# A change to a kernel

A Trainium2 kernel in Tile. Each change is traced through the code before it is run; then its result is given, and at the end why.

## The inputs

From the reference program:

~~~python
D_MODEL = 1024
BATCH = 1
SEQ = 512
DEPTH = 1
N_MEM = 256
M_HEADS = 4
M_HEAD_DIM = 128
M_WIDTH = M_HEADS * M_HEAD_DIM
M_CONV = 4
M_CHUNK = 64
A_HEADS = 8
A_NOPE = 64
A_ROPE = 32
A_QK = A_NOPE + A_ROPE
A_VDIM = 64
A_WIDTH = A_HEADS * A_VDIM
A_Q_RANK = 256
A_KV_RANK = 128
ROPE_THETA = 10000.0
Q_BLOCK = 128
X_HEADS = 4
X_HEAD_DIM = D_MODEL // X_HEADS
N_EXPERTS = 32
TOP_K = 4
D_EXPERT = D_MODEL
SWIGLU_ALPHA = 1.702
SWIGLU_LIMIT = 7.0
MOE_BLOCK = 128
DN_ALPHA = (2.0 * DEPTH) ** 0.25
DN_BETA = (8.0 * DEPTH) ** -0.25
EPS = 1e-5
IN_SPLITS = (A_Q_RANK, A_KV_RANK, A_ROPE, M_WIDTH, M_WIDTH, M_WIDTH, M_HEADS, M_HEADS, D_MODEL, D_MODEL)
IN_OFFSETS = tuple(int(v) for v in np.cumsum(IN_SPLITS)[:-1])
D_IN = int(sum(IN_SPLITS))
kernel_name = 'hybrid_mlstm_mla_gated_moe_deepnorm'
~~~

The reference program's inputs, by name, type and shape:

~~~text
x: float32 [1, 512, 1024]
mem: float32 [1, 256, 1024]
positions: int32 [1, 512]
w_in: float32 [1, 1024, 4008]
b_igate: float32 [1, 4]
b_fgate: float32 [1, 4]
conv_w: float32 [1, 4, 512]
conv_b: float32 [1, 512]
w_mq: float32 [1, 4, 128, 128]
w_mk: float32 [1, 4, 128, 128]
g_mhead: float32 [1, 512]
w_mskip: float32 [1, 512]
g_qlat: float32 [1, 256]
g_kvlat: float32 [1, 128]
w_uq: float32 [1, 256, 768]
w_ukv: float32 [1, 128, 1024]
w_br_m: float32 [1, 512, 1024]
w_br_a: float32 [1, 512, 1024]
w_mix_out: float32 [1, 1024, 1024]
ln1_g: float32 [1, 1024]
ln1_b: float32 [1, 1024]
w_cq: float32 [1, 1024, 1024]
w_ckv: float32 [1, 1024, 2048]
w_co: float32 [1, 1024, 1024]
ln2_g: float32 [1, 1024]
ln2_b: float32 [1, 1024]
w_router: float32 [1, 1024, 32]
b_router: float32 [1, 32]
w_gu: float32 [1, 32, 1024, 2048]
b_gu: float32 [1, 32, 2048]
w_dn: float32 [1, 32, 1024, 1024]
b_dn: float32 [1, 32, 1024]
ln3_g: float32 [1, 1024]
ln3_b: float32 [1, 1024]
~~~

## The kernel

This version passes the check below. Parts that the changes do not touch are left out, as marked.

~~~python
import math
from contextlib import ExitStack
import numpy as np
import concourse.bass as bass
import concourse.tile as tile
from concourse import mybir
from concourse.bass import ts, ds
F32 = mybir.dt.float32
F32R = mybir.dt.float32r
BF = mybir.dt.bfloat16
I32 = mybir.dt.int32
U32 = mybir.dt.uint32
AF = mybir.ActivationFunctionType
OP = mybir.AluOpType
# ... lines 15 to 19 left out
NONE = 8192
CAP = 192
# ... lines 22 to 92 left out
def half(t, n):
    return t[n] if isinstance(t, list) else t[:, ts(n, 512)]
class Trunk:
# ... lines 96 to 98 left out
        self.nlo, self.pool_share = 0, ()
# ... lines 100 to 106 left out
    def split(self, hi, lo, src, lo_eng=None):
        nc = self.nc
        return nc.scalar.copy(hi, src).ins, (lo_eng or nc.vector).tensor_sub(lo, src, hi.bitcast(F32)).ins
    def weight(self, src, shape, raw=None):
        if raw is None:
            raw = self.fetch(src, shape)
        p = self.turn("w")
        hi = p.tile([128] + shape, F32R, name="whi", tag="whi")
        lo = p.tile([128] + shape, F32R, name="wlo", tag="wlo")
        e = self.lo_engine()
        self.split(hi, lo, raw, e)
        return hi, lo
    def weight_small(self, src, shape):
        raw = self.t2("wraw2", shape)
        self.nc.sync.dma_start(raw, src)
        hi, lo = self.rt("ws", "wh2", shape), self.rt("ws", "wl2", shape)
        self.split(hi, lo, raw)
# ... lines 124 to 128 left out
    def ps(self, name, tag="c", dt=F32, shape=(512,)):
        return self.psum.tile([128] + list(shape), dt, name=name, tag=tag, bufs={"tp": 2, "f": 2, "c": 4, "ga": 2, "gb": 2, "y": 2}[tag])
    def mm3(self, out, w, x, start, stop):
        mm = self.nc.tensor.matmul
        mm(out, w[0], x[0], start=start, stop=False)
        mm(out, w[0], x[1], start=False, stop=False)
        mm(out, w[1], x[0], start=False, stop=stop)
    def rstd(self, dst, var, scale=1.0):
        nc = self.nc
        nc.scalar.activation(dst, var, AF.Ln, bias=self.eps[:dst.shape[0]], scale=scale)
        nc.scalar.activation(dst, dst, AF.Exp, scale=-0.5)
    def rstd_col(self, dst, var):
        nc = self.nc
        nc.gpsimd.tensor_scalar(dst, var, EPS, None, op0=OP.add)
        nc.gpsimd.tensor_tensor(dst, dst, self.mhalf, op=OP.pow)
    def rings(self, kind, *pools):
        seq = sorted((i / n, j) for j, (p, n) in enumerate(pools) for i in range(n))
        self.ring[kind] = [[pools[j][0] for _, j in seq], 0]
    def turn(self, kind):
        r = self.ring[kind]
        r[1] += 1
        return r[0][(r[1] - 1) % len(r[0])]
    def fetch(self, src, shape):
        raw = self.turn("r").tile([128] + shape, F32, name="raw", tag="raw")
        self.nc.sync.dma_start(raw, src)
# ... lines 154 to 160 stand in the diff
        nc.gpsimd.dma_start(self.cols, a["cols"])
        self.eps = p.tile([128, 1], F32, name="eps")
        nc.vector.memset(self.eps, EPS)
        self.mhalf = p.tile([128, 1], F32, name="mhalf")
        nc.gpsimd.memset(self.mhalf, -0.5)
        ij = p.tile([128, 128], F32, name="ij")
        nc.gpsimd.iota(ij, pattern=[[1, 128]], base=0, channel_multiplier=-1, allow_small_or_imprecise_dtypes=True)
        self.ident = p.tile([128, 128], F32, name="ident")
        nc.vector.tensor_scalar(self.ident, ij, 0.0, None, op0=OP.is_equal)
        self.identr = p.tile([128, 128], F32R, name="identr")
        nc.vector.tensor_scalar(self.identr, ij, 0.0, None, op0=OP.is_equal)
# ... lines 172 to 174 left out
        nc.vector.tensor_scalar(self.onesr, ij, 0.0, 1.0, op0=OP.mult, op1=OP.add)
        self.cen = p.tile([128, 128], F32, name="cen")
        nc.vector.tensor_scalar(self.cen, self.ident, 1.0 / 128, None, op0=OP.subtract)
# ... lines 178 to 180 left out
    def load_xT(self):
        nc, a = self.nc, self.a
        self.xT = []
        p = self.turn("w")
        raw = self.turn("r").tile([128, 8, 128], F32, name="raw", tag="raw")
        wh, wl = [p.tile([128, 8, 128], F32R, name=n, tag=n) for n in ("whi", "wlo")]
        self.w0 = wh, wl
        for k in range(8):
            if k % self.W0 == 0:
                c = slice(k, k + self.W0)
                nc.sync.dma_start(raw[:, c], a["wt"][0][:, c])
            xr = self.t2("xraw")
            nc.sync.dma_start(xr, a["xT"][k * 128:(k + 1) * 128, :])
            if k % self.W0 == 0:
                self.split(wh[:, c], wl[:, c], raw[:, c])
            hi, lo = self.rt("xT", "xTh"), self.rt("xT", "xTl")
            self.split(hi, lo, xr)
            self.xT.append((hi, lo))
    def proj_tile(self, i, name):
        w = self.weight(self.a["wt"][i], [8, 128]) if i else self.w0
# ... lines 201 to 220 left out
    def small_tile(self):
# ... lines 222 to 245 left out
        pp = [self.rows.tile([128, 768], F32, name=f"pp{i}", tag="row") for i in range(2)]
# ... lines 247 to 274 left out
        self.sel = p.tile([36, 4, 128], F32, name="sel")
        nc.gpsimd.memset(self.sel, 1.0)
        for r in (0, 32):
            t = self.sel[r:r + 4]
            nc.gpsimd.affine_select(t, t, pattern=[[1, 4], [0, 128]], compare_op=OP.is_equal, fill=0.0,
                                    base=0, channel_multiplier=-1)
# ... lines 281 to 316 left out
    def mlstm_head(self, h):
# ... lines 318 to 337 left out
        for j in range(4):
# ... lines 339 to 346 left out
            nc.gpsimd.affine_select(dt[:, :128], dt[:, :128], pattern=[[1, 128]], compare_op=OP.is_ge, fill=0.0,
                                    base=0, channel_multiplier=-1)
# ... lines 349 to 400 left out
        for tiles, c0, n in (((5, 6), 28, 256), ((7,), 30, 128)):
# ... lines 402 to 446 left out
    def mla_pair(self, g):
# ... lines 448 to 454 left out
        for par in range(2):
# ... lines 456 to 474 left out
            for b in range(4):
# ... lines 476 to 483 left out
                pt = self.ps("pt", "tp")
                for kb in range(b + 1):
                    nc.tensor.transpose(pt[:, ts(kb, 128)], p[:, ts(kb, 128)], self.ident)
                src = pt.rearrange("p (k q) -> p k q", q=128)
# ... lines 488 to 510 left out
        for _ in range(self.FILL[at]):
# ... lines 512 to 547 left out
    def project_tok(self, lhs, wsrc, place, bank="c", mid=lambda: None):
        ws = []
        for k in range(8):
# ... lines 551 to 554 left out
            raw = self.fetch(wsrc[k], [1024])
# ... lines 556 to 574 left out
    def layer_norm(self, z, out, gb, add=None):
# ... lines 576 to 588 left out
    def transpose_tok(self, x, b, xT):
        nc = self.nc
        for g in range(2):
            pt = self.ps("pt", "tp")
# ... lines 593 to 597 left out
    def mixer(self):
# ... lines 599 to 603 left out
        with ExitStack() as es:
            E = es.enter_context
            self.pA = E(tc.tile_pool(name="pA", bufs=1, side="right"))
            self.rows = E(tc.tile_pool(name="rows", bufs=2, side="right"))
            self.pg = E(tc.tile_pool(name="pg", bufs=1, side="right"))
# ... lines 609 to 636 left out
    def memory_early(self):
# ... lines 638 to 643 left out
        for k in range(4):
            raw = self.t2("mraw", [2, 256])
# ... lines 646 to 658 left out
    def memory_kv(self):
        nc, tc, a = self.nc, self.tc, self.a
        memT = []
        for k in range(4):
            raw = self.t2("mraw", [2, 256])
# ... lines 664 to 668 left out
        for i in range(4):
            raw = self.t2("kraw", [2, 256])
# ... lines 671 to 688 left out
    def cross(self, K, V):
        nc, tc, a = self.nc, self.tc, self.a
        oT = []
        for h in range(4):
            q = []
            for i in range(2):
                w = self.weight(a["wcq"][2 * h + i], [8, 128])
                o = self.ps("cq", "f")
                for t in range(2):
                    c = ts(t, 256)
                    for k in range(8):
                        self.mm3(o[:, c], (w[0][:, k], w[1][:, k]), (self.x1T[k][0][:, c], self.x1T[k][1][:, c]), k == 0, k == 7)
                hi, lo = self.rt("cq", "cqh"), self.rt("cq", "cql")
                self.split(hi, lo, o)
                q.append((hi, lo))
            pT = [(self.rt("cq", "cph"), self.rt("cq", "cpl")) for _ in range(2)]
            for b in range(4):
                s = self.ps("cs")
                for i in range(2):
                    self.mm3(s[:, :256], (q[i][0][:, ts(b, 128)], q[i][1][:, ts(b, 128)]), K[2 * h + i], i == 0, i == 1)
                p = self.softmax(s, 256, 1.0 / 16)
                pt = self.ps("cpt", "tp")
                for j in range(2):
                    nc.tensor.transpose(pt[:, ts(j, 128)], p[:, ts(j, 128)], self.ident)
                for j in range(2):
                    self.split(pT[j][0][:, ts(b, 128)], pT[j][1][:, ts(b, 128)], pt[:, ts(j, 128)])
            for i in range(2):
                o = self.ps("co")
                n, c = divmod(2 * h + i, 4)
                for j in range(2):
                    v = V[j, n]
                    self.mm3(o, (v[0][:, ts(c, 128)], v[1][:, ts(c, 128)]), pT[j], j == 0, j == 1)
                hi, lo = self.rt("mix", "oh"), self.rt("mix", "ol")
                self.split(hi, lo, o)
                oT.append((hi, lo))
        return oT
    def dense(self):
        nc, tc, a = self.nc, self.tc, self.a
        with ExitStack() as es:
            E = es.enter_context
            self.base = E(tc.tile_pool(name="base", bufs=1, side="right"))
            self.pt2 = E(tc.tile_pool(name="t2", bufs=8, side="right"))
            self.tags(self.base, xT=16)
            self.tags(self.pt2, t2=8)
            self.mixer()
# ... lines 734 to 739 stand in the diff
            self.mix = [self.gated(m) for m in range(8)]
            gb = self.gains("ln1")
            x1d = self.dram.tile([512, 1024], F32, name="x1d")
            self.x1T = [(self.rt("xT", "x1h"), self.rt("xT", "x1l")) for _ in range(8)]
            def xtile(src, b):
                t = self.pb.tile([128, 1024], F32, name="x1", tag="x1", bufs=2)
                nc.gpsimd.dma_start(t, src[ts(b, 128), :])
                return t
            def residual(t, po):
                for n in range(2):
                    nc.vector.scalar_tensor_tensor(half(t, n), half(t, n), ALPHA, po[n], op0=OP.mult, op1=OP.add)
            done = []
            def turn():
                while done:
                    self.transpose_tok(*done.pop(0), self.x1T)
            for b, po in self.project_tok(self.mix, a["wmix"], [None] * 3 + ["y"] * 4 + ["t2"], mid=turn):
# ... lines 756 to 759 left out
                done.append((t, b))
            turn()
            kv = self.memory_kv()
            oT = self.cross(*kv)
            gb = self.gains("ln2")
            self.router_init()
            def finish():
                while done:
                    b, t = done.pop(0)
# ... lines 769 to 775 stand in the diff
                for n in range(2):
                    nc.gpsimd.dma_start(t[n], x1d[ts(b, 128), ts(n, 512)])
                residual(t, po)
                self.layer_norm(t, t, gb)
                for n in range(2):
# ... lines 781 to 787 stand in the diff
        nc.gpsimd.dma_start(self.wr, a["wr"])
        self.br = p.tile([128, 32], F32, name="br")
        nc.gpsimd.dma_start(self.br, a["br"].to_broadcast([128, 32]))
        self.io32 = p.tile([128, 32], F32, name="io32")
        nc.gpsimd.iota(self.io32, pattern=[[1, 32]], base=0, channel_multiplier=0, allow_small_or_imprecise_dtypes=True)
        io = self.t2("placesf", [CAP])
        nc.gpsimd.iota(io, pattern=[[1, CAP]], base=1, channel_multiplier=0, allow_small_or_imprecise_dtypes=True)
        self.places = p.tile([128, CAP], BF, name="places")
        nc.vector.tensor_copy(self.places, io)
        self.tri = p.tile([128, 128], BF, name="tri")
        nc.vector.tensor_scalar(self.tri, self.ij, 0.0, None, op0=OP.is_gt)
        self.onesb = p.tile([128, 128], BF, name="onesb")
        nc.vector.memset(self.onesb, 1.0)
        self.M = p.tile([128, 4, 32], BF, name="M")
        self.pm = p.tile([128, 4, 32], F32, name="pm")
        self.VT = p.tile([128, 4, 32, 8], BF, name="VT")
        self.G = p.tile([128, 4, 32], F32, name="G")
# ... lines 805 to 819 stand in the diff
        for g in range(2):
            pt = self.ps("pt", "tp")
            for j in range(4):
                nc.tensor.transpose(pt[:, ts(j, 128)], half(x2, g)[:, ts(j, 128)], self.ident)
            nc.scalar.copy(xt[g].rearrange("p k t -> p (k t)"), pt)
        o = self.ps("lg", "tp")
# ... lines 826 to 829 left out
        mx = st.tile([128, 8], F32, name="mx", tag="mx")
        nc.vector.max(mx, lg[:, 0])
        ix = st.tile([128, 8], U32, name="ix", tag="ix")
        nc.vector.max_index(ix, mx, lg[:, 0])
        ixf = st.tile([128, 4], F32, name="ixf", tag="ixf")
        nc.vector.tensor_copy(ixf, ix[:, :4])
        eq = st.tile([128, 32, 4], F32, name="eq", tag="eq", bufs=2)
        nc.vector.tensor_tensor(eq, self.io32[:, :, None].to_broadcast([128, 32, 4]),
                                ixf[:, None, :].to_broadcast([128, 32, 4]), op=OP.is_equal)
        M = self.M[:, b]
        with nc.allow_low_precision(reason="0 or 1"):
            nc.vector.reduce_sum(M, eq, axis=AX.X)
        pp = self.ps("pp", "tp")
# ... lines 843 to 845 left out
        nc.vector.scalar_tensor_tensor(self.pm[:, b], pp[:, :32], 1.0, M, op0=OP.add, op1=OP.mult)
        g = st.tile([128, 8], F32, name="g", tag="g")
        nc.vector.tensor_scalar(g[:, 4:5], mx[:, 0:1], -1.0, None, op0=OP.mult)
        nc.scalar.activation(g[:, 0:4], mx[:, 0:4], AF.Exp, bias=g[:, 4:5], accum_out=g[:, 5:6])
        nc.scalar.activation(lg[:, 1], lg[:, 0], AF.Exp, bias=g[:, 4:5])
        nc.vector.reciprocal(g[:, 6:7], g[:, 5:6])
        nc.vector.scalar_tensor_tensor(self.G[:, b], lg[:, 1], g[:, 6:7], M, op0=OP.mult, op1=OP.mult)
        self.gate_parts(self.VT[:, b, :, 2:5], self.G[:, b], 32)
# ... lines 854 to 860 left out
    def router_end(self):
        nc, p = self.nc, self.route
        pc = self.ps("pc", "tp")
        for b in range(4):
            nc.tensor.matmul(pc[:, :32], self.onesb, self.M[:, b], start=b == 0, stop=b == 3)
        self.countf = p.tile([128, 32], F32, name="countf")
        nc.vector.tensor_copy(self.countf, pc[:, :32])
        self.count = p.tile([1, 32], I32, name="count")
        nc.vector.tensor_copy(self.count, pc[0:1, :32])
        self.most = p.tile([1, 1], I32, name="most")
        m = p.tile([1, 1], F32, name="mostf")
        nc.vector.reduce_max(m, pc[0:1, :32], axis=AX.X)
        nc.vector.tensor_copy(self.most, m)
    def one_hots(self, e, pool):
        oh = pool.tile([128, 4, CAP], BF, name="oh", tag="oh", bufs=1)
        for b in range(4):
            self.nc.gpsimd.tensor_scalar(oh[:, b], self.places, self.pm[:, b, e:e + 1], None, op0=OP.is_equal)
        return oh
# ... lines 879 to 903 stand in the diff
            self.bdn = self.weight_32(a["bdn"])
        pt = self.ps("pgt", "tp")
        nc.tensor.transpose(pt[:32, :128], self.G[:, b], self.ident)
        gh, gl = self.rt("cq", "gth", [128]), self.rt("cq", "gtl", [128])
        self.split(gh[:32], gl[:32], pt[:32, :128])
        for n in range(2):
            o = self.ps("pbd", "f")
            self.mm3(o, (gh[:32], gl[:32]), (self.bdn[n][0][:32], self.bdn[n][1][:32]), True, True)
            nc.vector.scalar_tensor_tensor(half(x2, n), half(x2, n), ALPHA, o, op0=OP.mult, op1=OP.add)
            nc.sync.dma_start(self.based[ts(b, 128), ts(n, 512)], half(x2, n))
    def weight_32(self, src):
        res = []
        for n in range(2):
            raw = self.t2("bdnraw")
            self.nc.gpsimd.dma_start(raw[:32], src[:, ts(n, 512)])
            hi, lo = self.rt("cq", "bdnh"), self.rt("cq", "bdnl")
            self.split(hi[:32], lo[:32], raw[:32])
            res.append((hi, lo))
        return res
    def x_tiles(self, xg, x=None, part=(0, 1)):
        nc = self.nc
        x = x or self.mx.tile([128, 8, 2, 128], F32R, name="xe", tag="xe", bufs=self.XB)
        for g in part:
            self.turn4(x[:, 4 * g:4 * g + 4], xg[:, ts(g, 512)], "xt")
        return x
    def turn4(self, out, src, name):
        pt = self.ps(name, "tp")
        for j in range(4):
            self.nc.tensor.transpose(pt[:, ts(j, 128)], src[:, ts(j, 128)], self.ident)
        self.split(out[:, :, 0], out[:, :, 1], pt.rearrange("p (k t) -> p k t", t=128))
    def swiglu(self, pg, pl, g, l):
        nc = self.nc
        nc.vector.tensor_scalar(g, pg, 7.0, None, op0=OP.min)
        a = nc.scalar.activation(g, g, AF.Gelu_apprx_sigmoid)
# ... lines 938 to 974 stand in the diff
        r = slice(64 * half, 64 * half + 64)
        for j in range(n):
            nc.tensor.transpose(pt[:, ts(j, 64)], src[:, ts(j, 128)], self.ident[r, r])
        v = pt[:, :n * 64].rearrange("p (k t) -> p k t", t=64)
        self.split(out[:, :, 0:64], out[:, :, 64:128], v)
    def fold(self, t, p):
        self.nc.scalar.copy(t, p[64:128])
        self.nc.vector.tensor_add(t, t, p[0:64])
    def more_swiglu(self, p, l, i):
        g = self.mx.tile([128, 512], F32, name="mg", tag="mg", bufs=self.SB["mg"])[64 * i:64 * i + 64]
        for t, q in ((g, p[0]), (l, p[1])):
            self.fold(t, q)
        self.swiglu(g, l, g, l)
    def more_down(self, p, route):
        nc = self.nc
        y = self.mx.tile([128, 1024], F32, name="ysb", tag="ysb", bufs=self.YB)[:64]
        for n in range(2):
# ... lines 992 to 1007 stand in the diff
        self.more = m = {"x": p.tile([128, 8, 128], F32R, name="mrx", bufs=1),
                         "h": [p.tile([128, 4, 128], F32R, name=f"mrh{i}", bufs=1) for i in range(2)],
                         "xg": p.tile([64, 1024], F32, name="mrxg", bufs=1)}
        nc.gpsimd.memset(m["xg"], 0.0)
        order = [(x, part, k) for e in range(33) for x, parts in ((e, (0, 1)), (e - 1, (2,))) if 0 <= x < 32
                 for part in parts for k in range(8)]
        start = {key[:2]: i for i, key in enumerate(order) if key[2] == 0}
        raws, ready_w = {}, {}
        self.nfetch = self.nsplit = 0
        def fetch_to(cnt):
            while self.nfetch < min(cnt, len(order)):
                e, part, k = key = order[self.nfetch]
# ... lines 1020 to 1059 stand in the diff
            split_to(self.at + self.lead.pop(0))
        def weights(e, part):
            return lambda k: ready_w[e, part, k]
        def routing(e):
            route[e] = self.route_expert(e, self.mx, self.oh, self.SL)
# ... lines 1065 to 1126 stand in the diff
        rv = nc.values_load(self.most[0:1, 0:1], min_val=0, max_val=512)
        with tc.If(rv > CAP):
            big = p.tile([128, 4, 4, 32], F32, name="ovb", tag="hx", bufs=self.HB)
            s = p.tile([128, 16, 32], F32, name="ovs", tag="hx", bufs=self.HB)
            block, place, t, pos = [big[:, i] for i in range(4)]
            ext, first, last, c = s[:, 0], s[:, 1], s[:, 2], s[:, 3]
            pp = [s[:, 4 + 2 * i:6 + 2 * i].rearrange("p a b -> p (a b)") for i in range(2)]
            nc.vector.tensor_scalar(ext, self.countf, float(CAP), None, op0=OP.is_gt)
            for lim in (CAP + 128.0, CAP + 256.0):
# ... lines 1136 to 1145 left out
            nc.vector.tensor_copy(last, pp[k][:, 32:])
            nc.vector.tensor_sub(first, last, ext)
            nc.vector.tensor_scalar(pos, self.pm, 1.0, None, op0=OP.subtract)
            nc.vector.tensor_scalar(block, pos, float(CAP), None, op0=OP.is_ge)
            nc.vector.tensor_scalar(place, pos, CAP + 128.0, None, op0=OP.is_ge)
            nc.vector.tensor_scalar(t, pos, CAP + 256.0, None, op0=OP.is_ge)
            nc.vector.tensor_add(place, place, t)
            nc.vector.tensor_add(t, place, block)
            nc.vector.scalar_tensor_tensor(place, place, -128.0, pos, op0=OP.mult, op1=OP.add)
            nc.vector.tensor_scalar(place, place, 1.0 - CAP, None, op0=OP.add)
            nc.vector.tensor_add(t, t, first[:, None, :].to_broadcast([128, 4, 32]))
            nc.vector.tensor_mul(block, block, t)
            n = s[:, 8, 0:1]
            nc.vector.tensor_copy(n, last[:, 31:32])
            ni = p.tile([1, 1], I32, name="ovn", tag="ixx", bufs=5)
            nc.vector.tensor_copy(ni, n[0:1])
            total = nc.values_load(ni[0:1, 0:1], min_val=0, max_val=15)
# ... lines 1163 to 1167 left out
                w = self.wraw.tile([128, 1024], F32, name="raw", tag="raw")
                nc.sync.dma_start(w, src.rearrange("o p n -> (o p) n"))
                return w
            def turn(src, out):
                pt = self.ps("ot", "tp")
                for j in range(4):
                    nc.tensor.transpose(pt[:, ts(j, 128)], src[:, ts(j, 128)], self.ident)
                nc.vector.tensor_copy(out.rearrange("p k t -> p (k t)"), pt)
            with tc.For_i(0, total, 1):
                nc.vector.tensor_scalar(ctr, ctr, 1.0, None, op0=OP.add)
                r = s[:, 9]
                nc.vector.tensor_scalar(t, block, ctr, None, op0=OP.is_equal)
                for i, src in enumerate((place, self.G)):
                    nc.vector.tensor_mul(pos, t, src)
                    nc.vector.reduce_sum(r[:, 4 * i:4 * i + 4], pos, axis=AX.X)
                vt = p.tile([128, 4, 8], BF, name="ovt", tag="ovt", bufs=1)
                nc.vector.tensor_copy(vt, self.VT[:, :, 0, :])
                self.gate_parts(vt[:, :, 2:5], r[:, 4:8], 4)
                nc.vector.tensor_scalar(c, first, ctr, None, op0=OP.is_lt)
                nc.vector.tensor_scalar(ext, last, ctr, None, op0=OP.is_ge)
                nc.vector.tensor_mul(c, c, ext)
                nc.vector.tensor_mul(c, c, self.io32)
                nc.vector.reduce_sum(s[:, 8, 2:3], c, axis=AX.X)
                ei = p.tile([1, 1], I32, name="ove", tag="ixx", bufs=5)
                nc.vector.tensor_copy(ei, s[0:1, 8, 2:3])
                reg = nc.sync.value_load(ei[0:1, 0:1], min_val=0, max_val=31)
                o = self.ps("osl", "tp")
                oh = p.tile([128, 4, CAP], BF, name="ooh", tag="oh", bufs=1)
                for b in range(4):
                    nc.gpsimd.tensor_scalar(oh[:, b, :128], self.places[:, :128], r[:, b:b + 1], None, op0=OP.is_equal)
                    nc.tensor.matmul(o[:, 0:8], oh[:, b, :128], vt[:, b, :], start=b == 0, stop=b == 3)
                ix, gate = self.slot(o[:, 0:8], p, "m")
                self.gather(self.xg, ix)
                xh = p.tile([128, 2, 8, 128], F32, name="oxh", tag="xe", bufs=self.XB)
                x, h = xh[:, 0], xh[:, 1]
                for g in range(2):
                    turn(self.xg[:, ts(g, 512)], x[:, 4 * g:4 * g + 4])
                for half in range(2):
                    ps = [self.ps("ogu", "ga") for _ in range(2)]
                    for n in range(2):
                        bg = p.tile([1, 512], F32, name="obg", tag="ml", bufs=self.SB["ml"])
                        cc = half * 1024 + n * 512
                        nc.sync.dma_start(bg, a["bgu"][ds(reg, 1), cc:cc + 512])
                        nc.tensor.matmul(ps[n], ones, bg, start=True, stop=False)
                    for k in range(8):
# ... lines 1213 to 1219 stand in the diff
                    for n in range(2):
                        nc.tensor.matmul(py[n], h[:, k], w[:, ts(n, 512)], start=k == 0, stop=k == 7)
                y = p.tile([128, 1024], F32, name="oy", tag="ysb", bufs=self.YB)
                for n in range(2):
                    nc.scalar.mul(y[:, ts(n, 512)], py[n], gate)
                self.scatter(y, ix)
    def finish(self):
        nc, tc, a = self.nc, self.tc, self.a
        with tc.tile_pool(name="fin", bufs=1, reuse_waits="tile") as p:
            self.pb = p
            out = [p.tile([128, 1024], F32, name="fo", tag="fo", bufs=4) for _ in range(4)]
            gb = self.gains("ln3", nc.sync)
            for b in range(4):
                z = p.tile([128, 1024], F32, name="fz", tag="fz", bufs=4)
                nc.sync.dma_start(z, self.based[ts(b, 128), :])
# ... lines 1235 to 1239 left out
    def build(self):
        nc, tc, a = self.nc, self.tc, self.a
        with ExitStack() as es:
            E = es.enter_context
            self.const = E(tc.tile_pool(name="const", bufs=1))
            self.pst = E(tc.tile_pool(name="pst", bufs=4))
            self.dram = E(tc.tile_pool(name="dram", bufs=1, space=bass.MemoryType.DRAM))
            self.x2d = self.dram.tile([512, 1024], F32, name="x2d")
            self.based = self.dram.tile([512, 1024], F32, name="based")
            self.constants()
            with ExitStack() as e2:
# ... lines 1251 to 1256 left out
                with tc.tile_pool(name="psum", bufs=6, space=PSUM) as self.psum:
                    self.dense()
                wraw2 = E2(tc.tile_pool(name="wraw2", bufs=self.NRAW, side="right", reuse_waits="tile"))
                whl2 = E2(tc.tile_pool(name="whl2", bufs=self.NHL, side="right", reuse_waits="tile"))
                self.mx = E2(tc.tile_pool(name="mx", bufs=2, side="right", reuse_waits="tile"))
                self.rings("r", (wraw2, self.NRAW), (wraw, 3))
                self.rings("w", (whl, 3), (whl2, self.NHL))
                with tc.tile_pool(name="psum2", bufs=2, space=PSUM, reuse_waits="tile") as self.psum:
# ... lines 1265 to 1278 left out
~~~

## The check

Each version is built for the chip and then run in the instruction-level simulator with its race detector on. The run must end, and the outputs must be finite and agree with the reference within bounds. A version can fail by a data race, a semaphore race, a deadlock, NaN or inf, wrong values, a read of memory that it has not written, or a refusal by the build. The simulator fills memory that was never written with NaN and refuses most reads of bytes that still belong to an earlier tile. Tile gives a tile its slot at its first write; tiles of one tag take their slots in the order in which the code first writes them, while other ready work may be reordered; a deadlock over slots is found when the kernel is built. The race detector takes semaphore waits and drains, with what follows from them, as order. Queue order serves between TensorE's matmuls and transposes, except in the row-tile case below; on another engine it does not order a compute instruction's write after an earlier compute instruction's read, whatever the distance. It also counts as data races, when nothing orders them, two engines on one PSUM bank and 32-partition quadrant, reads included; two matmuls from different row tiles of one tiling mode into one bank and quadrant; and two Pool instructions in which different Q7 cores both read or both write the same 16 partitions, the cores being counted from each operand's start partition. A wait on an engine's compute instruction covers its earlier compute instructions. Most reads of SBUF or PSUM bytes last written under another tensor's name are refused, padding included.

## Change 1, to the kernel above

~~~diff
--- before.py
+++ after.py
@@ -154,7 +154,7 @@
         return raw
     def lo_engine(self):
         self.nlo += 1
-        return self.nc.gpsimd if self.nlo % self.POOL_MOD in self.pool_share else self.nc.vector
+        return self.nc.gpsimd if self.nlo in self.pool_share else self.nc.vector
     def constants(self):
         nc, p, a = self.nc, self.const, self.a
         self.cols = p.tile([128, 40], F32, name="cols")
@@ -734,6 +734,7 @@
             self.route = self.es_left.enter_context(tc.tile_pool(name="route", bufs=1, reuse_waits="tile"))
             self.xg = self.route.tile([128, 1024], F32, name="xg")
             nc.gpsimd.memset(self.xg, 0.0)
+            self.xs = self.xg[:, 0:512]
             self.pb = E(tc.tile_pool(name="pb", bufs=1, side="right", reuse_waits="tile"))
             self.tags(self.pb, y=16, mix=16, cq=9)
             self.reload_y()
@@ -769,7 +770,8 @@
                     self.router_block(b, t)
                     if b == 3:
                         self.first = self.route_expert(0, self.route, self.one_hots(0, self.route))
-                        self.gather(self.xg, self.first[0][0])
+                        self.router_end()
+                        self.gather_expert(self.count[0:1, 0:1], self.first)
                     self.base_block(b, t)
             for b, po in self.project_tok(oT, a["wco"], [None] * 3 + ["xT"] * 4 + ["y"], "f", finish):
                 t = [self.pb.tile([128, 512], F32, name="x2", tag="y", bufs=16) for _ in range(2)]
@@ -781,7 +783,6 @@
                     (nc.sync if b == 3 else nc.gpsimd).dma_start(self.x2d[ts(b, 128), ts(n, 512)], t[n])
                 done.append((b, t))
             finish()
-            self.router_end()
     def router_init(self):
         nc, p, a = self.nc, self.route, self.a
         self.wr = p.tile([128, 8, 32], F32, name="wr")
@@ -805,15 +806,25 @@
         nc.gpsimd.memset(self.VT, 0.0)
         pid = p.tile([128, 1], F32, name="pid")
         nc.gpsimd.iota(pid, pattern=[[0, 1]], base=0, channel_multiplier=1, allow_small_or_imprecise_dtypes=True)
+        pid2 = p.tile([128, 1], F32, name="pid2")
+        nc.gpsimd.iota(pid2, pattern=[[0, 1]], base=0, channel_multiplier=2, allow_small_or_imprecise_dtypes=True)
+        self.offs = p.tile([128, 1], F32, name="offs")
+        nc.gpsimd.memset(self.offs[0:64], 2.0 * NONE)
+        nc.gpsimd.memset(self.offs[64:128], 2.0 * NONE + 1)
         for b in range(4):
             nc.gpsimd.tensor_copy(self.VT[:, b, :, 0], pid.to_broadcast([128, 32]))
             nc.gpsimd.memset(self.VT[:, b, :, 1], 128.0 * b - NONE)
-        self.esel = p.tile([128, 32], F32R, name="esel")
+            nc.gpsimd.tensor_copy(self.VT[:, b, :, 5], pid2.to_broadcast([128, 32]))
+            nc.gpsimd.memset(self.VT[:, b, :, 6], 2 * (128.0 * b - NONE))
+        self.esel = p.tile([128, 2, 32], F32R, name="esel")
         e = p.tile([128, 32], F32, name="eself")
         for i in range(4):
             nc.gpsimd.iota(e[32 * i:32 * i + 32], pattern=[[1, 32]], base=0, channel_multiplier=-1,
                            allow_small_or_imprecise_dtypes=True)
-        nc.vector.tensor_scalar(self.esel, e, 0.0, None, op0=OP.is_equal)
+        for j in range(2):
+            nc.vector.tensor_scalar(self.esel[:, j], e, 0.0, None, op0=OP.is_equal)
+        for r, j in ((slice(0, 64), 1), (slice(64, 128), 0)):
+            nc.vector.memset(self.esel[r, j].bitcast(F32), 0.0)
     def router_block(self, b, x2):
         nc, st = self.nc, self.pst
         xt = [self.t2("x2T", [4, 128]) for _ in range(2)]
@@ -879,25 +890,44 @@
     def route_expert(self, e, pool, oh, bank="tp"):
         nc = self.nc
         o = self.ps("sl", bank)
-        for n, c in ((128, 0), (CAP - 128, 128)):
+        for n, c in ((128, 0), (CAP - 128, 16)):
             for b in range(4):
-                nc.tensor.matmul(o[:n, c:c + 8], oh[:, b, c:c + n], self.VT[:, b, e, :], start=b == 0, stop=b == 3)
-        return [self.slot(o[:n, c:c + 8], pool, t) for n, c, t in ((128, 0, "m"), (CAP - 128, 128, "x"))]
+                nc.tensor.matmul(o[:n, c:c + 8], oh[:, b, 128 * (c > 0):128 * (c > 0) + n], self.VT[:, b, e, :],
+                                 start=b == 0, stop=b == 3)
+        for b in range(4):
+            for r in (slice(0, 64), slice(64, 128)):
+                nc.tensor.matmul(o[r, 8:16], oh[:, b, 0:64], self.VT[:, b, e, :], start=b == 0, stop=b == 3)
+        return self.slot(o[:, 0:8], pool, "m"), self.slot(o[:CAP - 128, 16:24], pool, "x"), self.slot(o[:, 8:16], pool, "s")
     def slot(self, o, pool, t):
         nc, n = self.nc, o.shape[0]
         ix = pool.tile([128, 1], I32, name="ix" + t, tag="ix" + t, bufs=1 if pool is self.route else 5)[:n]
-        nc.vector.tensor_scalar(ix, o[:, 0:1], o[:, 1:2], float(NONE), op0=OP.add, op1=OP.add)
+        if t == "s":
+            nc.vector.tensor_scalar(ix, o[:, 5:6], o[:, 6:7], self.offs, op0=OP.add, op1=OP.add)
+        else:
+            nc.vector.tensor_scalar(ix, o[:, 0:1], o[:, 1:2], float(NONE), op0=OP.add, op1=OP.add)
         g = pool.tile([128, 1], F32, name="g" + t, tag="g" + t, bufs=1 if pool is self.route else 5)[:n]
         nc.vector.reduce_sum(g, o[:, 2:5], axis=AX.X)
         return ix, g
-    def gather(self, xg, ix):
+    def cond(self, c, *engines):
+        return self.nc.values_load(c[0:1, 0:1], engines=engines, min_val=0, max_val=512,
+                                   skip_runtime_bounds_check_because="a count of the 512 tokens")
+    def gather_expert(self, count, route):
+        with self.tc.If(self.cond(count, mybir.EngineType.Pool) < 65) as s:
+            self.gather(self.xs, route[2][0], True)
+        with s.Else():
+            self.gather(self.xg, route[0][0])
+    def rows_of(self, t, halves):
+        return (t.rearrange("t (h c) -> (t h) c", h=2), 1023) if halves else (t, 511)
+    def gather(self, xg, ix, halves=False):
+        src, last = self.rows_of(self.x2d, halves)
         return self.nc.gpsimd.indirect_dma_start(
-            out=xg, out_offset=None, in_=self.x2d, in_offset=bass.IndirectOffsetOnAxis(ap=ix[:, 0:1], axis=0),
-            bounds_check=511, oob_is_err=False).ins
-    def scatter(self, y, ix):
+            out=xg, out_offset=None, in_=src, in_offset=bass.IndirectOffsetOnAxis(ap=ix[:, 0:1], axis=0),
+            bounds_check=last, oob_is_err=False).ins
+    def scatter(self, y, ix, halves=False):
+        dst, last = self.rows_of(self.based, halves)
         self.nc.gpsimd.indirect_dma_start(
-            out=self.based, out_offset=bass.IndirectOffsetOnAxis(ap=ix[:, 0:1], axis=0), in_=y, in_offset=None,
-            bounds_check=511, oob_is_err=False, compute_op=OP.add)
+            out=dst, out_offset=bass.IndirectOffsetOnAxis(ap=ix[:, 0:1], axis=0), in_=y, in_offset=None,
+            bounds_check=last, oob_is_err=False, compute_op=OP.add)
     def base_block(self, b, x2):
         nc, a = self.nc, self.a
         if b == 0:
@@ -938,37 +968,77 @@
         nc.vector.tensor_scalar(l, pl, 7.0, -7.0, op0=OP.min, op1=OP.max)
         v = nc.vector.scalar_tensor_tensor(l, l, 1.0, g, op0=OP.add, op1=OP.mult)
         return a.ins, v.ins
-    def hidden_units(self, p):
+    def hidden_units(self, rv, p, more):
+        tc = self.tc
         g, l = [self.mx.tile([128, 512], F32, name=n, tag=n, bufs=self.SB[n]) for n in ("mg", "ml")]
-        self.swiglu(*p, g, l)
+        with tc.If(rv < 65) as s:
+            self.swiglu(p[0][0:64], p[0][64:128], g[:64], l[:64])
+        with s.Else():
+            self.swiglu(*p, g, l)
+            with tc.If(rv > 128):
+                self.more_swiglu(*more)
         return l
-    def hidden(self, h):
-        out = self.mx.tile([128, 4, 2, 128], F32R, name="hx", tag="hx", bufs=self.HB)
-        self.turn4(out, h, "ht")
-        return out
-    def products(self, rv, p, lhs, more, pm, ws, bias=None, pack=None):
+    def hidden(self, rv, units):
+        nc = self.nc
+        out = [self.mx.tile([128, 4, 2, 128], F32R, name="hx", tag="hx", bufs=self.HB) for _ in units]
+        whole = [self.mx.tile([128, 4, 64], F32, name="hs", tag="hs", bufs=self.HB) for _ in units]
+        with self.tc.If(rv < 65) as s:
+            for t, u in zip(whole, units):
+                pt = self.ps("hts", "tp")
+                for j in range(4):
+                    nc.tensor.transpose(pt[:, ts(j, 64)], u[:64, ts(j, 128)], self.ident[:64, :64])
+                nc.scalar.copy(t.rearrange("p k t -> p (k t)"), pt[:, :256])
+        with s.Else():
+            for t, u in zip(out, units):
+                self.turn4(t, u, "ht")
+        return out, whole
+    def tokens(self, rv):
+        nc = self.nc
+        out = self.mx.tile([128, 8, 2, 128], F32R, name="xe", tag="xe", bufs=self.XB)
+        whole = self.mx.tile([128, 8, 64], F32, name="xw", tag="xw", bufs=self.XB)
+        with self.tc.If(rv < 65) as s:
+            pt = self.ps("xts", "tp")
+            for j in range(4):
+                nc.tensor.transpose(pt[:, ts(j, 128)], self.xs[:, ts(j, 128)], self.ident)
+            nc.scalar.copy(whole.rearrange("p (h g) t -> p h g t", h=2), pt.rearrange("p (g h t) -> p h g t", g=4, h=2))
+        with s.Else():
+            self.x_tiles(self.xg, out)
+        return out, whole
+    def products(self, rv, p, lhs, small, more, pm, ws, bias=None, pack=None):
         nc, tc = self.nc, self.tc
+        mm = nc.tensor.matmul
+        if bias:
+            sel, row, w = self.esel, bias[0], bias[1]
         def first():
             for k in range(8):
                 for n in range(2):
                     if k == 0 and bias:
-                        nc.tensor.matmul(p[n], bias[0].to_broadcast([64, 128]), bias[1][n], start=True, stop=False)
-                    self.mm3(p[n], (lhs(k)[:, 0], lhs(k)[:, 1]), [w[:, ts(n, 512)] for w in ws(k)],
+                        mm(p[n], sel[:, n, row:row + 1].to_broadcast([128, 128]), w, start=True, stop=False)
+                    self.mm3(p[n], (lhs(k)[:, 0], lhs(k)[:, 1]), [w[:, ts(n, 512)] for w in ws(k)[:2]],
                              k == 0 and not bias, k == 7)
-        with tc.If(rv > 128) as c:
-            if pack and bias:
-                pack()
-            first()
-            if pack and not bias:
-                pack()
+        with tc.If(rv < 65) as s:
+            for n in range(2 if bias else 0):
+                mm(p[0][64 * n:64 * n + 64], sel[:, n, row:row + 1].bitcast(F32).to_broadcast([128, 64]), w.bitcast(F32),
+                   start=True, stop=False)
             for k in range(8):
                 for n in range(2):
-                    nc.tensor.matmul(pm[n], more(k), ws(k)[0][:, ts(n, 512)], start=k == 0, stop=False)
-                    if k == 0 and bias:
-                        nc.tensor.matmul(pm[n][:64], bias[0].to_broadcast([64, 64]), bias[1][n], start=False, stop=False)
-                    nc.tensor.matmul(pm[n], more(k), ws(k)[1][:, ts(n, 512)], start=False, stop=k == 7)
-        with c.Else():
-            first()
+                    mm(p[0][64 * n:64 * n + 64], small(k), ws(k)[2][:, ts(n, 512)], start=k == 0 and not bias, stop=k == 7)
+        with s.Else():
+            with tc.If(rv > 128) as c:
+                if pack and bias:
+                    pack()
+                first()
+                if pack and not bias:
+                    pack()
+                for k in range(8):
+                    for n in range(2):
+                        mm(pm[n], more(k), ws(k)[0][:, ts(n, 512)], start=k == 0, stop=False)
+                        if k == 0 and bias:
+                            mm(pm[n][0:64], sel[:, n, row:row + 1].bitcast(F32).to_broadcast([128, 64]), w.bitcast(F32),
+                               start=False, stop=False)
+                        mm(pm[n], more(k), ws(k)[1][:, ts(n, 512)], start=False, stop=k == 7)
+            with c.Else():
+                first()
     def pack(self, out, src, n, half=0):
         nc = self.nc
         pt = self.ps("mt", "tp")
@@ -992,16 +1062,15 @@
             self.fold(y[:, ts(n, 512)], p[n])
             nc.scalar.mul(y[:, ts(n, 512)], y[:, ts(n, 512)], route[1])
         self.scatter(y, route[0])
-    POOL_MOD, SHARE = 24, (4, 12, 20)
-    NRAW, NHL, PRE = 8, 9, 8
+    NRAW, NHL, PRE = 14, 5, 8
     XB, HB, SB, YB = 1, 2, {"mg": 1, "ml": 2}, 1
     def experts(self):
         nc, tc, a = self.nc, self.tc, self.a
         p = self.mx
-        raw = self.turn("r").tile([128, 1024], F32, name="bguraw", tag="raw")
+        raw = self.turn("r").tile([128, 2, 512], F32, name="bguraw", tag="raw")
         for i in range(4):
-            nc.sync.dma_start(raw[32 * i:32 * i + 32], a["bgu"][:, ts(i // 2, 1024)])
-        self.bgu = p.tile([128, 1024], F32R, name="bgu", bufs=1)
+            nc.sync.dma_start(raw[32 * i:32 * i + 32], a["bgu"].rearrange("e (h j c) -> e h j c", h=2, j=2)[:, :, i // 2])
+        self.bgu = p.tile([128, 2, 512], F32R, name="bgu", bufs=1)
         nc.scalar.copy(self.bgu, raw)
         for r in (slice(32, 64), slice(96, 128)):
             nc.vector.tensor_sub(self.bgu[r], raw[r], self.bgu[r].bitcast(F32))
@@ -1020,40 +1089,47 @@
                 raws[key] = self.fetch(a["wdn"][e, k] if part == 2 else a["wgu"][e, part, k], [1024])
                 self.nfetch += 1
         def split_to(cnt):
-            while self.nsplit < min(cnt, len(order)):
-                fetch_to(self.nsplit + self.NRAW)
-                key = order[self.nsplit]
-                ready_w[key] = self.weight(None, [1024], raws.pop(key))
-                self.nsplit += 1
+            cnt = min(cnt, len(order))
+            fetch_to(cnt)
+            while self.nsplit < cnt:
+                e = order[self.nsplit][0]
+                some = []
+                while self.nsplit < cnt and order[self.nsplit][0] == e:
+                    some.append(order[self.nsplit])
+                    self.nsplit += 1
+                for key in some:
+                    q = self.turn("w")
+                    ready_w[key] = [q.tile([128, 1024], F32R, name=n, tag=n) for n in ("whi", "wlo")] + [raws.pop(key)]
+                with tc.If(rv[e][1] > 64):
+                    for key in some:
+                        self.split(*ready_w[key])
         def number(e):
             c = self.mx.tile([1, 1], I32, name="number", tag="number", bufs=4)
             nc.gpsimd.tensor_copy(c, self.count[0:1, e:e + 1])
             return c
-        def cond(c, *engines):
-            return nc.values_load(c[0:1, 0:1], engines=engines, min_val=0, max_val=512,
-                                  skip_runtime_bounds_check_because="a count of the 512 tokens")
+        cond = self.cond
         PE, DVE, ACT, POOL = (mybir.EngineType.PE, mybir.EngineType.DVE, mybir.EngineType.Activation, mybir.EngineType.Pool)
-        self.pool_share, self.nlo = self.SHARE, 0
         def more_gather(c, r):
             with tc.If(cond(c, POOL) > 128):
                 self.gather(m["xg"], r[1][0])
+        def conds(c):
+            return cond(c, PE, DVE, ACT), cond(c, DVE, ACT), cond(c, DVE, ACT, POOL)
         count = number(0)
         more_gather(count, self.first)
         route = self.first
-        x = self.x_tiles(self.xg)
+        rv, route, h, lm, count = {0: conds(count)}, {0: route}, {}, {}, {0: count, 1: number(1)}
+        x, xw = self.tokens(rv[0][0])
         split_to(self.PRE)
-        fetch_to(self.PRE + self.NRAW)
+        fetch_to(self.RAW)
         def bias(e, half):
-            r = slice(64 * half, 64 * half + 64)
-            return self.esel[r, e:e + 1], [self.bgu[r, ts(n, 512)] for n in range(2)]
-        def conds(c):
-            return cond(c, PE), cond(c, DVE, ACT), cond(c, PE, DVE, ACT), cond(c, DVE, ACT, POOL)
-        def run(e, part, rv, *args, **kw):
+            return e, self.bgu[:, half]
+        def run(e, part, *args, **kw):
             at = start[e, part] + 8
             split_to(at)
-            self.products(rv, *args, **kw)
+            self.products(rv[e][0], *args, **kw)
             for k in range(8):
                 del ready_w[e, part, k]
+            fetch_to(at + self.RAW)
             self.at, self.lead = at, list(self.LEAD[part])
             ahead()
         def ahead():
@@ -1065,62 +1141,59 @@
             if e < 31:
                 count[e + 1] = number(e + 1)
                 self.oh = self.one_hots(e + 1, self.mx)
-        rv, route, h, lm, count = {0: conds(count)}, {0: route}, {}, {}, {0: count, 1: number(1)}
         self.oh = self.one_hots(1, self.mx)
         with tc.manual_schedule(engines={getattr(mybir.EngineType, n) for n in self.MANUAL}):
             routing(1)
-            self.gather(self.xg, route[1][0][0])
+            self.gather_expert(count[1], route[1])
             for e in range(33):
                 f = e - 1
                 if e < 32:
                     pa, pma, pb, pmb = [[self.ps("gu", t) for _ in range(2)] for t in ("ga", "y", "gb", "ga")]
-                    xk, mk = lambda k: x[:, k], lambda k: m["x"][:, k]
-                    run(e, 0, rv[e][2], pa, xk, mk, pma, weights(e, 0), bias(e, 0), lambda: self.pack(m["x"], m["xg"], 8))
+                    xk, xs, mk = lambda k: x[:, k], lambda k: xw[:, k], lambda k: m["x"][:, k]
+                    run(e, 0, pa, xk, xs, mk, pma, weights(e, 0), bias(e, 0), lambda: self.pack(m["x"], m["xg"], 8))
                 if e < 31:
+                    rv[e + 1] = conds(count[e + 1])
                     more_gather(count[e + 1], route[e + 1])
-                if e < 30 and self.RT == 0:
+                if e < 30:
                     routing(e + 2)
                 if e < 32:
-                    ua = self.hidden_units(pa)
-                if e < 30 and self.RT == 1:
-                    routing(e + 2)
-                if e < 32:
-                    with tc.If(rv[e][1] > 128):
-                        lm[e] = self.mx.tile([128, 512], F32, name="lm", tag="lm", bufs=2)
-                        self.more_swiglu(pma, lm[e][:64], 0)
+                    lm[e] = self.mx.tile([128, 512], F32, name="lm", tag="lm", bufs=2)
+                    ua = self.hidden_units(rv[e][1], pa, (pma, lm[e][:64], 0))
                     ahead()
-                    run(e, 1, rv[e][0], pb, xk, mk, pmb, weights(e, 1), bias(e, 1))
+                    run(e, 1, pb, xk, xs, mk, pmb, weights(e, 1), bias(e, 1))
                 if e < 31:
-                    rv[e + 1] = conds(count[e + 1])
-                    x = self.x_tiles(self.xg)
+                    x, xw = self.tokens(rv[e + 1][0])
                 if e < 30:
-                    self.gather(self.xg, route[e + 2][0][0])
+                    self.gather_expert(count[e + 2], route[e + 2])
                 if e < 32:
                     ahead()
-                    ub = self.hidden_units(pb)
-                    ahead()
-                    with tc.If(rv[e][1] > 128):
-                        self.more_swiglu(pmb, lm[e][64:], 1)
+                    ub = self.hidden_units(rv[e][1], pb, (pmb, lm[e][64:], 1))
                     ahead()
                 if 0 < e < 33:
                     p, pd = [[self.ps("y", t) for _ in range(2)] for t in ("y", "gb")]
-                    run(f, 2, rv[f][2], p, lambda k: h[f, k // 4][:, k % 4], lambda k: m["h"][k // 4][:, k % 4], pd,
-                        weights(f, 2), pack=lambda: [self.pack(m["h"][n], lm[f][64 * n:64 * n + 64], 4, n) for n in range(2)])
+                    run(f, 2, p, lambda k: h[f][0][k // 4][:, k % 4], lambda k: h[f][1][k // 4][:, k % 4],
+                        lambda k: m["h"][k // 4][:, k % 4], pd, weights(f, 2),
+                        pack=lambda: [self.pack(m["h"][n], lm[f][64 * n:64 * n + 64], 4, n) for n in range(2)])
                 if e < 32:
-                    h[e, 0], h[e, 1] = self.hidden(ua), self.hidden(ub)
+                    h[e] = self.hidden(rv[e][0], (ua, ub))
                 if 0 < e < 33:
                     ahead()
                     y = self.mx.tile([128, 1024], F32, name="ysb", tag="ysb", bufs=self.YB)
-                    for n in range(2):
-                        nc.scalar.mul(y[:, ts(n, 512)], p[n], route[f][0][1])
-                    self.scatter(y, route[f][0][0])
+                    with tc.If(rv[f][2] < 65) as s:
+                        nc.scalar.mul(y[:, :512], p[0], route[f][2][1])
+                        self.scatter(y[:, :512], route[f][2][0], True)
+                    with s.Else():
+                        for n in range(2):
+                            nc.scalar.mul(y[:, ts(n, 512)], p[n], route[f][0][1])
+                        self.scatter(y, route[f][0][0])
+                        with tc.If(rv[f][2] > 128):
+                            self.more_down(pd, route[f][1])
                     ahead()
-                    with tc.If(rv[f][3] > 128):
-                        self.more_down(pd, route[f][1])
         self.overflow()
-    SL, RT = "tp", 0
+    SL = "tp"
     MANUAL = "PE", "DVE", "Activation", "Pool"
-    LEAD = (12, 12), (8, 8, 8, 9), (5, 5, 8)
+    LEAD = (8, 8), (8, 8, 8), (5, 5, 8)
+    RAW = 17
     def overflow(self):
         nc, tc, a = self.nc, self.tc, self.a
         p = self.mx
@@ -1213,7 +1286,9 @@
                         w = slab(a["wgu"][ds(reg, 1), half, k])
                         for n in range(2):
                             nc.tensor.matmul(ps[n], x[:, k], w[:, ts(n, 512)], start=False, stop=k == 7)
-                    turn(self.hidden_units(ps), h[:, 4 * half:4 * half + 4])
+                    g, l = [p.tile([128, 512], F32, name="o" + n, tag=n, bufs=self.SB[n]) for n in ("mg", "ml")]
+                    self.swiglu(*ps, g, l)
+                    turn(l, h[:, 4 * half:4 * half + 4])
                 py = [self.ps("oy", "y") for _ in range(2)]
                 for k in range(8):
                     w = slab(a["wdn"][ds(reg, 1), k])
~~~

### Trace

1. The hunks in order.
- `lo_engine`: drops `POOL_MOD`; `pool_share` stays `()`, so every `lo` subtraction goes to VectorE.
- `dense`: `xs = xg[:, 0:512]`; `router_end` moves ahead of `gather_expert` at `b == 3`.
- `router_init`: adds `pid2`, `offs`, VT columns 5 and 6; `esel` becomes [128, 2, 32] F32R with two memsets through `.bitcast(F32)`.
- `route_expert`: third slot "s" in columns 8:16; slot "x" moves to columns 16:24.
- `gather`/`scatter`: half-row view, bound 1023.
- `hidden_units`, `hidden`, `tokens`, `products`: a `rv < 65` branch; tags `hs`, `xw`; fp32 matmuls on raw slabs.
- `experts`: `NRAW, NHL` 14, 5; `bgu` [128, 2, 512]; splits under `If(> 64)`; `RAW = 17`; `conds` has three values.
- `overflow`: `swiglu` inlined.

2. `router_end` now follows `router_block(3, t)`, which writes `M[:, 3]`, so all four blocks exist before the count matmuls. `self.count` is written before `gather_expert` loads it.

3. Indices of slot "s". The half-row of token t = 128b + p is 2t + h. Columns 5 and 6 give 2p + 256b − 16384, and `offs` adds 16384 or 16385. For b = 3, p = 127 the rows are 1022 and 1023, inside `bounds_check=last`. An empty place gives 16384, which is skipped. In bf16, 2p ≤ 254 is exact. 256b − 16384 is 64·(4b − 256), with magnitudes 256, 252, 248, 244, also exact. Both pointer scalars are F32.

4. Do the groups in bank `o` clear each other's bits? The order is columns 0:8 (128 partitions), 16:24 (64), then 8:16. Each of the first two groups ends before the next `start`. In the last loop, b = 0 starts rows 0:64 (quadrants 0, 1) and then rows 64:128 (quadrants 2, 3). The Trainium skill, page "PSUM — Partial Sum Buffer", states that a first matmul clears bits, not data, and only on the quadrants it writes. The two interleaved groups are therefore independent, and the finished columns keep their values. All have K = 128, one row tile.

5. Bias layout. `raw[32i:32i+32]` takes `[:, :, i // 2]`: partitions 0:64 hold j = 0 (gate), 64:128 hold j = 1 (linear), and the free index is `half`. Rows 32:64 and 96:128 become `lo`. `esel[:, 0]` is zeroed on 64:128 and `esel[:, 1]` on 0:64. So `sel[:, n, row]` against `bgu[:, half]` sums hi + lo of part n. This matches `cc = half * 1024 + n * 512` in `overflow`. The small branch reads both as F32 views, M = 64, into quadrants 0–1 or 2–3 of `p[0]`, again independent groups.

6. Is `nc.vector.memset(self.esel[r, j].bitcast(F32), 0.0)` an allowed producer for a tile that an F32R matmul reads in `first()`? The bytes are written under the same name, after the `is_equal` writes, and Tile orders them. Every other printed F32R write names the F32R view. The Trainium skill does not say whether the build demands this; the point stays open as a possible refusal. The same holds for an F32 matmul with `start=False` between F32R ones in `pm[n]`, where the values add correctly because the bits are set by `start=k == 0`.

7. `tokens`, small branch. `xs` partition q < 64 holds half 0 of place q, q ≥ 64 half 1. Transpose j yields columns (g = j, h, t). The copy puts them at k = 4h + g, features 512h + 128g, which is chunk k. Rows never gathered hold the memset zeros or earlier finite tokens, and their scatter index is out of range.

8. `hidden`, small branch. `l[:64]` is written by `swiglu(p[0][0:64], p[0][64:128], …)` and only `u[:64]` is read. The instructions with two SBUF inputs take `l[:64]` and `g[:64]`, both starting at partition 0. The down product puts columns n·512 of place q on partition 64n + q, which matches `route[f][2]`. `y[:, :512]` is fully written before the scatter.

9. Conditional tiles. Every reader of `whi`/`wlo`, `xe`, `hx`, `lm` sits in a branch with count > 64 or > 128 of the same expert. The split has `rv[e][1] > 64`, the complement of `< 65`. `xw` and `hs` are written and read under `< 65`. Engines: `products`, `tokens`, `hidden` use `rv[e][0]` (PE, DVE, ACT); splits and `swiglu` use `rv[e][1]`, with `lo_eng` None; the scatter uses `rv[f][2]` with POOL. `rv[e+1]` is set before the first `split_to` that reaches expert e + 1: at e = 0 that is `split_to(24)` inside `run(0, 1)`, after `conds(count[1])`.

10. Raw slots. The ring has 14 + 3 = 17 places, `RAW = 17`. A raw slab is now read by the small-branch matmuls, so it lives until its `products`. After `run` at position `at`, `fetch_to(at + 17)` leaves slabs at … at + 16 live: 17. First trip: `fetch_to(17)`, run (0,0) with at = 8, fetch to 25. Slab i + 17 takes the pool of slab i, already consumed. `bguraw` is released by the copies before it. No surplus arises.

11. Split slots. The ring has 3 + 5 = 8 pairs, and `LEAD` now tops out at 8. After run (0,0), `split_to(16)` takes the eight pairs that `products` has just read. With (5, 5, 8) after part 2, the count goes 5 and then 8. Middle trip: order (e,0), (e,1), (e−1,2), each eight keys, one expert per `If`. Last trip: `cnt` is clipped to 768 and the list of three leads is popped three times. Parts 0 and 1 pop two of two and three of three. No write waits on a reader traced later.

12. Space per partition. Raw: +6 × 4096 = +24576. Pairs: −4 × 8192 = −32768. `hs`: 2 × 1024, `xw`: 2048, `esel` +128, small index tiles. The net is about −4 KiB, so SBUF shrinks.

13. PSUM tags. "ga" has two slots; `pmb` is first written in run (e,1), after `hidden_units` has read `pa`. "y": `pma` is read in `more_swiglu` before `p` is written. "gb": `pd` follows `ub`'s reads of `pb`. In small branches `p[1]` and the `pm` tiles stay unwritten and unread. `hs` with two slots: `h[f]` is consumed by run (f,2) before `hidden` writes `h[e]`. "tp" tiles allocated inside branches are read there.

14. Registers. Each expert loads three values on DVE and ACT, as before; at most f, e, e + 1 are live. POOL gains one short load in `gather_expert`.

15. Weighing. No printed line gives a fault certain on every schedule. The possible ones: a build refusal over the F32-view memset of `esel` or the mixed matmul dtypes (step 6), or a slot deadlock from tiles written in one branch only. The riskiest new access is the matmul read of `ws(k)[2]`, closed by `RAW = 17` with `fetch_to(at + self.RAW)` placed after `products`. The forecast is a pass.

Verdict before the run: it passes the check (chance of passing: 62 in 100).

### Result

The version deadlocked.

~~~text
DeadlockException: Deadlock detected!
Tile mg_6472 (needed by I-6471, BassTileConditionalBlock from kernel.py::978) is waiting for a slot of tag 'mg' (without tag= or offset=, a tile's tag is its name) of pool 'mx' (bufs=1); all of that tag's slots are held by mg_6460.
If the tiles on a line above must be live at the same time, raise bufs= for their tag or give some of them another tag.
  line 1350, in kernel: with tile.TileContext(nc) as tc:
~~~

## Trying a fix

Line 978, counted from the hunk header, is `with tc.If(rv > 128):` inside the `Else` of `hidden_units`. `mg_6460` is the `g` that `hidden_units` allocates, used in both branches and so held until the whole outer conditional ends. Within it `more_swiglu` asks for `mg_6472`, a second tile of tag `mg`, with `SB["mg"]` at 1. The inner block I-6471 waits for a slot that only the end of its own enclosing block frees. The change set this off by nesting `more_swiglu`. The same slip stands at `more_down`: it asks for a `ysb` inside the `Else` that holds `y`, with `YB = 1`. A repair must end the outer block before the second tile. Following sibling conditionals do so without more SBUF; raising `bufs=` would cost space.

~~~diff
--- before.py
+++ after.py
@@ -976,6 +976,6 @@
         with s.Else():
             self.swiglu(*p, g, l)
-            with tc.If(rv > 128):
-                self.more_swiglu(*more)
+        with tc.If(rv > 128):
+            self.more_swiglu(*more)
         return l
     def hidden(self, rv, units):
@@ -1187,6 +1187,6 @@
                             nc.scalar.mul(y[:, ts(n, 512)], p[n], route[f][0][1])
                         self.scatter(y, route[f][0][0])
-                        with tc.If(rv[f][2] > 128):
-                            self.more_down(pd, route[f][1])
+                    with tc.If(rv[f][2] > 128):
+                        self.more_down(pd, route[f][1])
                     ahead()
         self.overflow()
~~~

Each overflow block now follows the `< 65` conditional, so `g` and `y` have had their last use before the second `mg` or `ysb` is written. A count above 128 still implies the `Else` path, so values and engines stay the same, and no space is added. The remaining risks are hidden ones: a slot or pool limit met later, or a refusal over the F32 memset of `esel` or the mixed matmul dtypes. A pass is somewhat more likely than not. Chance of passing: 66 in 100.

The patched version passed the check.

The run confirms that the `mg` deadlock is gone and that the rest of the change builds and passes the check; it was not run on a chip. The patch cures the fault for the check and keeps the `rv < 65` branches. What it gives up is the nesting: for a count below 65 the test against 128 is made as well. The `more_down` hunk was not run alone, so its need is not proven. Ending the outer block is not the only possible repair, though the text before the run says that a repair must do so: the message itself also offers a larger `bufs=` or another tag; a larger `bufs=` or a new tag would take more SBUF.

## Why change 1 failed

A conditional block is scheduled as one unit, so a tile from outside that the block uses in both branches keeps its slot until the block ends. A nested block can therefore not take a slot that its enclosing block holds. Before the change, `self.more_swiglu(pma, lm[e][:64], 0)` and its partner for `pmb` stood in conditionals of their own after `hidden_units` had returned, when `g` had no reader left.

On a chip. The build stops while the instructions are being ordered, so no program exists and nothing reaches a chip.

The trace in hindsight. No step counted slots of the SBUF tags `mg` and `ysb`. Step 9, "Conditional tiles", listed `whi`/`wlo`, `xe`, `hx`, `lm`, `xw`, `hs` and of these tiles asked only whether readers and writers share a branch. Step 13 passed through `more_swiglu` for PSUM alone: "`pma` is read in `more_swiglu` before `p` is written". Step 1 lists for `hidden_units` only "a `rv < 65` branch"; no step names the move of `more_swiglu` and `more_down` into an `Else`.

Step 15's "No printed line gives a fault certain on every schedule" is therefore false, and so is its forecast of a pass. Its "a slot deadlock from tiles written in one branch only" names the kind of failure but not this mechanism: here the holder is written in both branches. Step 6's possible refusals concern lines that the patched version keeps unchanged, so they are no fault in this check; that settles nothing for the chip. Step 10's 17 and step 11's 8 and 768 recount correctly.

To carry over. When a helper call moves inside a `tc.If`/`Else`, list the tags that the helper allocates and count them together with the tiles of the same tag that were created outside and are used in that block, or that were written before it and are still used after it. A tile from outside that the block uses in both branches stays live for the whole block; the tiles of one tag that are live at the same time must not exceed `bufs`.
